# A change to a kernel

A Trainium2 kernel in Tile. Each change is traced through the code before it is run; then its result is given, and at the end why.

## The inputs

From the reference program:

~~~python
D_MODEL = 2048
BATCH = 1
SEQ = 1024
DEPTH = 1
DEC_BATCH = 1
DEC_SEQ = 64
PAST_LEN = 256
CHUNK = 64
N_META = 16
D_CONV_BR = 1024
CONV_A_W = 3
N_HEADS = 8
HEAD_DIM = 128
D_DELTA = N_HEADS * HEAD_DIM
D_QKV = 3 * D_DELTA
CONV_QKV_W = 4
D_MIX = D_CONV_BR + D_DELTA
PROJ_SIZES = (D_CONV_BR, D_CONV_BR, D_CONV_BR, D_CONV_BR, D_QKV, D_DELTA, N_HEADS, N_HEADS)
D_PROJ = sum(PROJ_SIZES)
PROJ_CUTS = [int(c) for c in np.cumsum(PROJ_SIZES)[:-1]]
EPS = 1e-6
kernel_name = "hymba_conv_gdn_stream_step"
_drawn_inputs = setup_inputs
def setup_inputs(seed: int = 0) -> dict:
    key = jax.random.key(seed)
    ks = jax.random.split(key, 16)
    f32 = jnp.float32
    nrm = jax.random.normal
    x_prompt = nrm(ks[0], (BATCH, SEQ, D_MODEL), f32)
    x_sample = nrm(ks[1], (DEC_BATCH, DEC_SEQ, D_MODEL), f32)
    state_conv_a = nrm(ks[2], (DEPTH, DEC_BATCH, CONV_A_W - 1, D_CONV_BR), f32)
    state_conv_qkv = nrm(ks[3], (DEPTH, DEC_BATCH, CONV_QKV_W - 1, D_QKV), f32)
    state_delta = 0.1 * nrm(ks[4], (DEPTH, DEC_BATCH, N_HEADS, HEAD_DIM, HEAD_DIM), f32)
    meta_tokens = nrm(ks[5], (N_META, D_MODEL), f32)
    norm_w = 1.0 + 0.02 * nrm(ks[6], (DEPTH, D_MODEL), f32)
    w_in = nrm(ks[7], (DEPTH, D_MODEL, D_PROJ), f32) * (D_MODEL ** -0.5)
    conv_a_w = nrm(ks[8], (DEPTH, CONV_A_W, D_CONV_BR), f32) * (CONV_A_W ** -0.5)
    conv_qkv_w = nrm(ks[9], (DEPTH, CONV_QKV_W, D_QKV), f32) * (CONV_QKV_W ** -0.5)
    a_log = jnp.log(jax.random.uniform(ks[10], (DEPTH, N_HEADS), f32, 1.0, 16.0))
    dt0 = jnp.exp(jax.random.uniform(ks[11], (DEPTH, N_HEADS), f32, math.log(1e-3), math.log(1e-1)))
    dt_bias = dt0 + jnp.log(-jnp.expm1(-dt0))
    o_norm_w = 1.0 + 0.02 * nrm(ks[12], (DEPTH, HEAD_DIM), f32)
    w_out = nrm(ks[13], (DEPTH, D_MIX, D_MODEL), f32) * (D_MIX ** -0.5)
    final_norm_w = 1.0 + 0.02 * nrm(ks[14], (D_MODEL,), f32)
    return {"x_prompt": x_prompt, "x_sample": x_sample,
            "state_conv_a": state_conv_a, "state_conv_qkv": state_conv_qkv, "state_delta": state_delta,
            "meta_tokens": meta_tokens, "norm_w": norm_w, "w_in": w_in, "conv_a_w": conv_a_w,
            "conv_qkv_w": conv_qkv_w, "a_log": a_log, "dt_bias": dt_bias, "o_norm_w": o_norm_w,
            "w_out": w_out, "final_norm_w": final_norm_w}
def setup_inputs(seed=0):
    import zlib
    import numpy as np
    out = dict(_drawn_inputs(seed))
    spreads = {}
    factors = {}
    for name, (base, spread) in spreads.items():
        noise = np.random.default_rng([zlib.crc32(name.encode()), seed]).standard_normal(out[name].shape)
        drawn = base * np.exp(spread * noise) if base else spread * noise
        out[name] = __import__('jax').numpy.asarray(drawn.astype(out[name].dtype))
    for name, factor in factors.items():
        out[name] = (out[name] * factor).astype(out[name].dtype)
    return out
~~~

## The kernel

This version passes the check below. Parts that the changes do not touch are left out, as marked.

~~~python
from collections import deque
from contextlib import ExitStack
import concourse.bass as bass
import concourse.tile as tile
from concourse import mybir
from concourse._compat import with_exitstack
F32 = mybir.dt.float32
F32R = mybir.dt.float32r
BF16 = mybir.dt.bfloat16
I32 = mybir.dt.int32
AF = mybir.ActivationFunctionType
ALU = mybir.AluOpType
PSUM = bass.MemoryType.PSUM
DRAM = bass.MemoryType.DRAM
P = 128
D = 2048
NK = D // P
NM = 16
NS = 64
NP_ = 1024
NH = 8
NCH = 9
NG = 3 * NH
EPS = 1e-6
BIG = 1e4
PIECES = ((0, 336), (336, 384), (720, 384))
PW = 384
KQ, QQ, VQ, ZQ = 0, 1, 2, 3
AB, AC, AX, AZ = 0, 1, 2, 3
# ... lines 30 to 33 left out
K_CW, K_CA, K_SQ, K_SA, K_NW, K_OW, K_AL, K_DT = 0, 96, 120, 192, 208, 224, 225, 233
NKP = 241
class Timed:
    def __init__(self, eng, clk, key, fixed, per):
        self._e, self._c, self._k, self._f, self._p = eng, clk, key, fixed, per
    def __getattr__(self, name):
        fn = getattr(self._e, name)
        def call(out, *a, **k):
            n = 1
            for d in out.shape[1:]:
                n *= d
            c = self._c
            c[self._k] = max(c[self._k], c["pe"]) + self._f + n * self._p
            return fn(out, *a, **k)
        return call
@with_exitstack
def hymba_kernel(ctx: ExitStack, tc: tile.TileContext, hT, x_prompt, x_sample, w_in, w_ba, w_out, cst1, cst2, par,
# ... lines 51 to 53 left out
    V = Timed(nc.vector, clk, "dve", 0.09, 0.00104)
    S = Timed(nc.scalar, clk, "act", 0.2, 0.00083)
    G, T, Q = nc.gpsimd, nc.tensor, nc.sync
    def mm(out, lhsT, rhs, start, stop):
        n = 1
        for d in rhs.shape[1:]:
            n *= d
        if lhsT.dtype == F32R:
            clk["pe"] += max(n / 2400 + 0.003, 0.107)
        else:
            clk["pe"] += 4 * max(n, lhsT.shape[1]) / 2400
        T.matmul(out, lhsT, rhs, start=start, stop=stop)
    def tr(out, in_, idn):
        clk["pe"] += 0.105
        T.transpose(out, in_, idn)
    dram = ctx.enter_context(tc.tile_pool(name="dram", bufs=1, space=DRAM))
    scr = [[[dram.tile([P, PW], F32, tag=f"s{h}{w}{p}", name=f"scr{h}{w}{p}") for p in range(3)] for w in range(4)]
           for h in range(NH)]
    yscr = [[dram.tile([P, PW], F32, tag=f"y{t}{p}", name=f"yscr{t}{p}") for p in range(3)] for t in range(16)]
    gscr = dram.tile([NH * NCH, P], F32, tag="gscr", name="gscr")
    e_in, e_out = ([dram.tile([1, 61952], F32, tag=f"{n}{i}", name=f"{n}{i}") for i in range(6)]
                   for n in ("e_in", "e_out"))
    knd, atd, qsd = ([dram.tile([P, 3, P], F32, tag=f"{n}{i}", name=f"{n}{i}") for i in range(NG)]
                     for n in ("knd", "atd", "qsd"))
    btd = [dram.tile([64, 3, 64], F32, tag=f"btd{i}", name=f"btd{i}") for i in range(NG)]
    kmd = [dram.tile([P, P], F32, tag=f"kmd{i}", name=f"kmd{i}") for i in range(NH)]
    def strided(t, dims):
        return bass.AP(t.tensor, t.offset, dims)
    def whole(t):
        return strided(t, [[416, P], [4448, 3], [1, P]])
    def blocks(t):
        return strided(t, [[4448, 12], [416, 32], [1, 32]])
    cpool = ctx.enter_context(tc.tile_pool(name="cpool", bufs=1))
    big = ctx.enter_context(tc.tile_pool(name="big", bufs=4))
    wpool = ctx.enter_context(tc.tile_pool(name="wpool", bufs=2))
    pj = ctx.enter_context(tc.tile_pool(name="pj", bufs=4, space=PSUM))
    mix = ctx.enter_context(ExitStack())
    cv = mix.enter_context(tc.tile_pool(name="cv", bufs=2))
    def const(shape, name, dt=F32):
        return cpool.tile(shape, dt, tag=name, name=name)
# ... lines 94 to 110 left out
    def rsqrt(y, t, v):
        V.tensor_scalar(t.bitcast(I32), v.bitcast(I32), 1, None, ALU.logical_shift_right)
        V.tensor_scalar(y.bitcast(I32), t.bitcast(I32), -1, 0x5F3759DF, ALU.mult, ALU.add)
        for _ in range(3):
            V.tensor_tensor(t, y, y, ALU.mult)
            V.scalar_tensor_tensor(t, t, -0.5, v, ALU.mult, ALU.mult)
            V.scalar_tensor_tensor(y, t, 1.5, y, ALU.add, ALU.mult)
    def rsqrt_of(pool, v, n, tag):
        y = pool.tile([P, n], F32, tag=tag + "y", name=tag + "y")
        t = pool.tile([P, n], F32, tag=tag + "t", name=tag + "t")
        rsqrt(y, t, v)
        return y
    big0 = big.tile([P, NK, 672], F32R, tag="big0", name="x0", bufs=1)
    xh, xl = [big0[:, :, 0:336]], [big0[:, :, 336:672]]
    raws = [big.tile([P, NK, PW], F32, tag="big", name=f"raw{p}") for p in (0, 1)]
    def x_tiles(p):
        for o, name in ((xh, "xh"), (xl, "xl")):
            o.append(big.tile([P, NK, PW], F32R, tag="big", name=f"{name}{p}"))
    x_tiles(1)
    convs = deque()
    gens = []
    done = set()
    state, scales, inv_done, pool_free = {}, {}, {}, [0.0]
    running = {}
    def step(it):
        try:
            d = next(it[1])
        except StopIteration:
            return False
        it[0] = max(clk.values()) + (d or 0.0)
        return True
    def pump():
        moved = True
        while moved:
            moved = False
            for k in list(running):
                if running[k][0] <= clk["pe"]:
                    moved = True
                    if not step(running[k]):
                        del running[k]
        while convs and clk["dve"] - clk["pe"] < 0.7:
            if not step(convs[0]):
                convs.popleft()
    def flush_convs():
        while convs:
            if not step(convs[0]):
                convs.popleft()
    class Weights:
        def __init__(self, specs, shape, *places):
            self.specs, self.shape, self.places = specs, shape, places
            self.bufs = [sum(p[2][i] for p in places) for i in range(2)]
            self.ahead = self.bufs[1]
            self.i = self.n_load = self.n_split = 0
            self.raw, self.out = deque(), deque()
        def room(self, i, kind, dt=F32R):
            pool, tag, bufs = self.places[i % len(self.places)]
            return pool.tile(self.shape, dt, tag=tag + kind, name="w" + kind, bufs=bufs[kind != "r"])
        def load(self):
            wr = self.room(self.n_load, "r", F32)
            Q.dma_start(wr, self.specs[self.n_load])
            self.raw.append(wr)
            self.n_load += 1
        def split(self):
            while self.n_load < min(self.n_split + self.bufs[0], len(self.specs)):
                self.load()
            wr = self.raw.popleft()
            wh = self.room(self.n_split, "h")
            S.copy(wh, wr)
            wl = self.room(self.n_split, "l")
            V.tensor_tensor(wl, wr, wh.bitcast(F32), ALU.subtract)
            self.out.append((wh, wl))
            self.n_split += 1
        def get(self):
            while self.n_split < min(self.i + self.ahead, len(self.specs)):
                self.split()
            self.i += 1
            return self.out.popleft()
    halo = {}
    def keep(w, src, i=0):
        t = cv.tile([P, 3], F32, tag=f"halo{w}{i}", name="halo", bufs=1)
        halo[w, i] = t[:, :src.shape[1]]
        V.tensor_copy(halo[w, i], src)
    def cvt(name, tag="raw"):
        return cv.tile([P, 387 if tag == "raw" else PW], F32, tag=tag, name=name,
                       bufs={"raw": 3, "acc": 2, "ac": 3}[tag])
    def taps(out, raw, n, w, width):
        V.tensor_scalar(out[:, :n], raw[:, 0:n], w[:, 0:1], None, ALU.mult)
        V.scalar_tensor_tensor(out[:, :n], raw[:, 1:1 + n], w[:, 1:2], out[:, :n], ALU.mult, ALU.add)
        yield
        for j in range(2, width):
            V.scalar_tensor_tensor(out[:, :n], raw[:, j:j + n], w[:, j:j + 1], out[:, :n], ALU.mult, ALU.add)
    def z_tile(h, p, ps):
        t = cvt("th")
        if p == 0:
            zr = cvt("zr")
            V.tensor_tensor(zr[:, :320], ps[:, 16:336], rs0[:, 16:336], ALU.mult)
            S.activation(t[:, :320], zr[:, :320], AF.Tanh, scale=0.5)
            yield
            o = cvt("zo", "acc")
            V.scalar_tensor_tensor(o[:, 0:64], t[:, 0:64], 1.0, zr[:, 0:64], ALU.add, ALU.mult)
            V.scalar_tensor_tensor(o[:, P:PW], t[:, 64:320], 1.0, zr[:, 64:320], ALU.add, ALU.mult)
            V.memset(o[:, 64:P], 0.0)
        else:
            o = cvt("zo", "acc")
            S.activation(t[:, :PW], ps[:, :PW], AF.Tanh, scale=0.5)
            V.scalar_tensor_tensor(o, t[:, :PW], 1.0, ps[:, :PW], ALU.add, ALU.mult)
            yield
        Q.dma_start(scr[h][ZQ][p], o)
        done.add((ZQ, h, p))
    def b_tile(h, w, p, ps):
        t24 = {QQ: 0, KQ: 8, VQ: 16}[w] + h
        raw = cvt("raw")
        if p == 0:
            n = 339
            m0 = 12 if w == QQ else 0
            V.tensor_tensor(raw[:, 86:342], ps[:, 80:336], rs0[:, 80:336], ALU.mult)
            V.tensor_tensor(raw[:, 3:67], ps[:, 16:80], rs0[:, 16:80], ALU.mult)
            V.tensor_tensor(raw[:, 70 + m0:86], ps[:, m0:16], rs0[:, m0:16], ALU.mult)
            V.tensor_copy(raw[:, 0:3], pk[:, K_SQ + 3 * t24:K_SQ + 3 * t24 + 3])
            V.memset(raw[:, 67:70 + m0], 0.0)
            V.tensor_copy(st_q[:, t24, 0, :], raw[:, 64:67])
            keep(w, raw[:, 339:342], h % 2)
        else:
            n = PW
            S.copy(raw[:, 3:387], ps[:, :PW])
            V.tensor_copy(raw[:, 0:3], halo[w, h % 2])
            if p == 2:
                V.tensor_copy(st_q[:, t24, 1, :], raw[:, 384:387])
            else:
                keep(w, raw[:, 384:387], h % 2)
        yield
        acc = cvt("acc", "acc")
        yield from taps(acc, raw, n, pk[:, K_CW + 4 * t24:K_CW + 4 * t24 + 4], 4)
        S.activation(raw[:, :n], acc[:, :n], AF.Tanh, scale=0.5)
        yield
        if p == 0:
            o = cvt("co", "acc")
            for d, s, m in ((0, 0, 64), (64, 67, 16), (P, 83, 256)):
                V.scalar_tensor_tensor(o[:, d:d + m], raw[:, s:s + m], 1.0, acc[:, s:s + m], ALU.add, ALU.mult)
            V.memset(o[:, 80:P], 0.0)
        else:
            o = acc
            V.scalar_tensor_tensor(o, raw[:, :PW], 1.0, acc, ALU.add, ALU.mult)
        Q.dma_start(scr[h][w][p], o)
        done.add((w, h, p))
    apc = {}
    def a_tile(j, w, p, ps):
        if w == AC:
            cs = cvt("cs", "ac")
            if p == 0:
                V.tensor_tensor(cs[:, 0:322], ps[:, 14:336], rs0[:, 14:336], ALU.mult)
            else:
                S.copy(cs, ps[:, :PW])
            apc[p] = cs
        elif w == AX:
            cs = apc[p]
            u = cvt("u")
            if p == 0:
                n = 322
                t = cvt("xt", "acc")
                V.tensor_tensor(t[:, 0:322], ps[:, 14:336], rs0[:, 14:336], ALU.mult)
                V.tensor_copy(u[:, 0:2], pk[:, K_SA + 2 * j:K_SA + 2 * j + 2])
                V.tensor_tensor(u[:, 2:66], t[:, 2:66], cs[:, 2:66], ALU.mult)
                V.tensor_tensor(u[:, 66:68], t[:, 0:2], cs[:, 0:2], ALU.mult)
                V.tensor_tensor(u[:, 68:324], t[:, 66:322], cs[:, 66:322], ALU.mult)
                V.tensor_copy(st_a[:, j, 0, :], u[:, 64:66])
                keep("a", u[:, 322:324], j % 2)
            else:
                n = PW
                V.tensor_tensor(u[:, 2:386], ps[:, :PW], cs, ALU.mult)
                V.tensor_copy(u[:, 0:2], halo["a", j % 2])
                if p == 2:
                    V.tensor_copy(st_a[:, j, 1, :], u[:, 384:386])
                else:
                    keep("a", u[:, 384:386], j % 2)
            yield
            yield from taps(cs, u, n, cah[:, 3 * j:3 * j + 3], 3)
        elif w == AZ:
            acc = apc[p]
            zr = cvt("za")
            if p == 0:
                V.tensor_tensor(zr[:, 0:320], ps[:, 16:336], rs0[:, 16:336], ALU.mult)
                yield
                t = cvt("th", "acc")
                S.activation(t[:, 0:320], zr[:, 0:320], AF.Tanh, scale=0.5)
                V.scalar_tensor_tensor(zr[:, 0:320], t[:, 0:320], 1.0, zr[:, 0:320], ALU.add, ALU.mult)
                V.tensor_tensor(acc[:, 0:64], zr[:, 0:64], acc[:, 0:64], ALU.mult)
                V.tensor_tensor(acc[:, 66:322], zr[:, 64:320], acc[:, 66:322], ALU.mult)
            else:
                S.activation(zr[:, :PW], ps[:, :PW], AF.Tanh, scale=0.5)
                V.scalar_tensor_tensor(zr[:, :PW], zr[:, :PW], 1.0, ps[:, :PW], ALU.add, ALU.mult)
                yield
                V.tensor_tensor(acc, zr[:, :PW], acc, ALU.mult)
        else:
            acc = apc.pop(p)
            y = cvt("ya", "raw")
            m = 320 if p == 0 else PW
            if p == 0:
                V.tensor_tensor(y[:, :m], ps[:, 16:336], rs0[:, 16:336], ALU.mult)
                yield
                V.tensor_tensor(y[:, :64], y[:, :64], acc[:, :64], ALU.mult)
                V.tensor_tensor(y[:, 64:m], y[:, 64:m], acc[:, 66:322], ALU.mult)
            else:
                V.tensor_tensor(y[:, :m], ps[:, :PW], acc, ALU.mult)
                yield
            Q.dma_start(yscr[j][p][:, :m], y[:, :m])
            done.add(("y", j, p))
        yield
    def post(kind, i, w, p, ps):
        if kind == "a":
            g = a_tile(i, w, p, ps)
        elif w == ZQ:
            g = z_tile(i, p, ps)
        else:
            g = b_tile(i, w, p, ps)
        it = [0.0, g]
        if step(it):
            convs.append(it)
    TILE0 = {("a", AB): 0, ("a", AC): 8, ("a", AX): 16, ("a", AZ): 24,
             ("b", QQ): 32, ("b", KQ): 40, ("b", VQ): 48, ("b", ZQ): 56}
    SKIP = {("a", AB): 16, ("a", AC): 14, ("a", AX): 14, ("a", AZ): 16,
            ("b", QQ): 12, ("b", KQ): 0, ("b", VQ): 0, ("b", ZQ): 16}
    ALLP = (0, 1, 2)
    AORD = (AC, AX, AZ, AB)
    jobs = [("a", j, w, (p,)) for p in ALLP for j in (0, 1) for w in AORD]
    NFIRST = len(jobs) // 3
# ... lines 337 to 341 left out
    YORD = [k for k in range(NK) if k not in (7, 15)] + [15, 7]
    stream = [None]
    def project(js, first=lambda k: None):
        ps = {}
        for j in js:
            for p in j[3]:
                ps[j[:3] + (p,)] = pj.tile([P, 512], F32, tag="pj", name=f"pj{p}")
# ... lines 349 to 362 left out
    def project_all(n):
        for _ in range(n):
            for key, ps in project([jobs.pop(0)]).items():
                post(*key, ps)
    with ExitStack() as pro:
        xs = pro.enter_context(tc.tile_pool(name="xs", bufs=1))
        pp = pro.enter_context(tc.tile_pool(name="pp", bufs=1, space=PSUM))
        one = xs.tile([P, P], F32, tag="one", name="one")
        V.memset(one, 1.0)
        W = stream[0] = Weights(chunks[:12 * NFIRST], [P, 4, P], (wpool, "w", (2, 2)), (xs, "p", (2, 2)))
        def x_load(o, p, k, n):
            a, m = PIECES[p]
            Q.dma_start(o[:, :, :m], hT[:, k:k + n, a:a + m])
        def x_pair(p, i):
            n = PIECES[p][1]
            if p < 2:
                return raws[p][:, 2 * i:2 * i + 2, :n]
            t = xs.tile([P, 2, PW], F32, tag="xr", name="xr", bufs=3)
            x_load(t, p, 2 * i, 2)
            return t
        def x_square(t, acc, i, eng):
            n = t.shape[2]
            d = acc if i == 0 else xs.tile([P, 2, PW], F32, tag="sq", name="sq", bufs=2)
            if eng is S:
                S.activation(d[:, :, :n], t, AF.Square)
            else:
                eng.tensor_tensor(d[:, :, :n], t, t, ALU.mult)
            if i:
                G.tensor_tensor(acc[:, :, :n], acc[:, :, :n], d[:, :, :n], ALU.add)
        def x_rstd(p, acc, out):
            n = PIECES[p][1]
            ps = pp.tile([P, 512], F32, tag="pp", name="ssx")
# ... lines 395 to 399 left out
            v = xs.tile([P, 3], F32, tag="v", name="v")
# ... lines 401 to 405 left out
            dg = xs.tile([P, 3, P], F32, tag="dg", name="dg")
# ... lines 407 to 409 left out
            ps = pp.tile([P, 512], F32, tag="pp", name="rsx")
# ... lines 411 to 414 left out
        def x_split(p, i, t):
            for j in range(2):
                k, n = 2 * i + j, t.shape[2]
                w = pk[:, K_NW + k:K_NW + k + 1]
                S.activation(xh[p][:, k, :n], t[:, j], AF.Copy, scale=w)
                V.scalar_tensor_tensor(xl[p][:, k, :n], t[:, j], w, xh[p][:, k, :n].bitcast(F32), ALU.mult,
                                       ALU.subtract)
        def x_later(p):
            acc = xs.tile([P, 2, PW], F32, tag="acc", name="sqa")
            ahead = deque()
            for i in range(NK):
# ... lines 426 to 432 left out
                if i == 8:
                    yield X_LAG[1]
                    rsb = xs.tile([P, PW], F32, tag="rsb", name="rsb")
# ... lines 436 to 442 left out
        X_LAG = (0.1, 2.6, 0.0, 3.4, 0.0, 1.8)
# ... lines 444 to 450 left out
        acc = xs.tile([P, 2, PW], F32, tag="acc", name="sqa")
        split = set()
        def first(kc):
            if kc in split:
                return
            split.add(kc)
            for i in (kc // 2, kc // 2 + 1):
                if i < 3:
                    x_square(x_pair(0, i), acc, i, G)
                x_split(0, i, x_pair(0, i))
        W.ahead = 1
        held = project([jobs.pop(0), jobs.pop(0)], first)
# ... lines 463 to 471 left out
        def posts(kc):
            if kc == 4:
                for key, ps in held.items():
                    post(*key, ps)
# ... lines 476 to 486 left out
    with ExitStack() as pro:
        xs = pro.enter_context(tc.tile_pool(name="gate", bufs=1))
        pp = pro.enter_context(tc.tile_pool(name="pg", bufs=2, space=PSUM))
        wb = xs.tile([P, NK, 16], F32, tag="wb", name="wb")
        Q.dma_start(wb, w_ba)
        project_all(1)
        wbs = xs.tile([P, NK, 32], F32R, tag="wbs", name="wbs")
        S.copy(wbs[:, :, 0:16], wb)
        V.tensor_tensor(wbs[:, :, 16:32], wb, wbs[:, :, 0:16].bitcast(F32), ALU.subtract)
        lg = xs.tile([32, NCH * P], F32, tag="lg", name="lg")
        V.memset(lg[:, 80:P], 0.0)
        for p in range(3):
            a, n = PIECES[p]
            ps = pj.tile([P, 512], F32, tag="pj", name="pjb")
            for k in range(NK):
                mm(ps[:32, :n], wbs[:, k, :], xh[p][:, k, :n], k == 0, False)
                mm(ps[:32, :n], wbs[:, k, :], xl[p][:, k, :n], False, k == NK - 1)
                pump()
            if p == 0:
                for d, s, m in ((0, 16, 64), (64, 0, 16), (P, 80, 256)):
                    V.tensor_tensor(lg[:, d:d + m], ps[:32, s:s + m], rs0[:32, s:s + m], ALU.mult)
            else:
                V.tensor_copy(lg[:, p * PW:(p + 1) * PW], ps[:32, :n])
        def gate():
            tl = xs.tile([P, NCH, 32], F32, tag="tl", name="tl")
            for c in range(NCH):
                tp = pp.tile([P, P], F32, tag="pp", name="tp")
                tr(tp[:, :32], lg[:, c * P:(c + 1) * P], ident[:32, :32])
                V.tensor_copy(tl[:, c, :], tp[:, :32])
                yield 0.0
            def t72(name):
                return xs.tile([P, NH, NCH], F32, tag=name, name=name)
            lb, la = t72("lb"), t72("la")
            for o, c0 in ((lb, 0), (la, 8)):
                V.tensor_tensor(o, tl[:, :, c0:c0 + 8].rearrange("p c h -> p h c"),
                                tl[:, :, 16 + c0:24 + c0].rearrange("p c h -> p h c"), ALU.add)
            th = t72("th")
            S.activation(th, lb, AF.Tanh, scale=0.5)
            V.tensor_scalar(hb, th, 0.25, 0.25, ALU.mult, ALU.add)
            V.tensor_scalar(nb, th, -0.5, -0.5, ALU.mult, ALU.add)
            V.tensor_tensor(la, la, pk[:, K_DT:K_DT + 8, None].to_broadcast([P, NH, NCH]), ALU.add)
            ab = t72("ab")
            S.activation(ab, la, AF.Abs)
            S.activation(ab, ab, AF.Exp, scale=-1.0)
            yield 0.3
            den, s1, s2, po = t72("den"), t72("s1"), t72("s2"), t72("po")
            V.tensor_scalar(den, ab, 2.0, None, ALU.add)
            V.reciprocal(den, den)
            V.tensor_tensor(s1, ab, den, ALU.mult)
            V.tensor_tensor(s2, s1, s1, ALU.mult)
            V.tensor_scalar(po, s2, 2.0 / 19, None, ALU.mult)
            yield 0.3
            for m in range(17, 1, -2):
                V.scalar_tensor_tensor(po, po, 2.0 / m, s2, ALU.add, ALU.mult)
            yield 0.5
            V.scalar_tensor_tensor(po, po, 2.0, s1, ALU.add, ALU.mult)
            V.scalar_tensor_tensor(po, la, 0.0, po, ALU.max, ALU.add)
            ea = xs.tile([P, 8], F32, tag="ea", name="ea")
            S.activation(ea, pk[:, K_AL:K_AL + 8], AF.Exp)
            V.tensor_scalar(ea, ea, -1.0, None, ALU.mult)
            g = t72("g")
            V.tensor_tensor(g, po, ea[:, :, None].to_broadcast([P, NH, NCH]), ALU.mult)
            c2 = xs.tile([P, NC2], F32, tag="c2", name="c2")
            Q.dma_start(c2, cst2)
            yield 2.8
            def summed(col, c0, c1):
                o = pp.tile([P, NH, NCH], F32, tag="pp", name="sm")
                mm(o[:, :, c0:c1], c2[:, col:col + P], g[:, :, c0:c1], True, True)
                return o[:, :, c0:c1]
            V.tensor_copy(gc[:, :, 0:1], summed(C_TRI0, 0, 1))
            V.tensor_copy(gc[:, :, 1:], summed(C_TRI, 1, NCH))
            gl, glm = t72("gl"), xs.tile([P, NH, 1], F32, tag="glm", name="glm")
            V.tensor_copy(gl[:, :, 0:1], summed(C_ONES, 0, 1))
            V.tensor_copy(glm, summed(C_ONEM, 0, 1))
            V.tensor_copy(gl[:, :, 1:], summed(C_ONE, 1, NCH))
            yield 0.3
            tp = pp.tile([P, P], F32, tag="pp", name="tp")
            tr(tp[:72, :], gc.rearrange("p h c -> p (h c)"), ident)
            gr = xs.tile([72, P], F32, tag="gr", name="gr")
            V.tensor_copy(gr, tp[:72, :])
            Q.dma_start(gscr, gr)
            yield 0.3
            S.activation(egl, gl, AF.Exp)
            V.tensor_copy(egs, egl[:, :, 0])
            eg = t72("eg")
            S.activation(eg, gc, AF.Exp)
            V.tensor_tensor(nbeg, eg, nb, ALU.mult)
            V.tensor_tensor(gl, gl, gc, ALU.subtract)
            V.tensor_scalar(gl, gl, 0.0, None, ALU.min)
            S.activation(kds, gl, AF.Exp)
            yield 0.3
            V.tensor_scalar(kds[:, :, 0], kds[:, :, 0], cst[:, C_RS:C_RS + 1], None, ALU.mult)
            V.tensor_tensor(glm, glm, gc[:, :, 0:1], ALU.subtract)
            V.tensor_scalar(glm, glm, 0.0, None, ALU.min)
            S.activation(kdm, glm[:, :, 0], AF.Exp)
            V.tensor_scalar(kdm, kdm, cst[:, C_RM:C_RM + 1], None, ALU.mult)
        running["gate"] = [0.0, gate()]
        project_all(1)
        while running:
            clk["pe"] += 0.5
            pump()
    done.add("gate")
    net = ExitStack()
    dn = net.enter_context(tc.tile_pool(name="dn", bufs=1))
    pd = net.enter_context(tc.tile_pool(name="pd", bufs=3, space=PSUM))
    po_ = net.enter_context(tc.tile_pool(name="po", bufs=1, space=PSUM))
    def tmp(name, tag, bufs, shape=(P, 3, P)):
        return dn.tile(list(shape), F32, tag=tag, name=name, bufs=bufs)
    def psd(name):
        return pd.tile([P, 4, P], F32, tag="pd", name=name)
    b32 = dn.tile([P, 3, P], F32, tag="b32", name="b32")
    b64 = dn.tile([P, 3, P], F32, tag="b64", name="b64")
    V.memset(b32, 0.0)
    V.memset(b64, 0.0)
    for e in e_out:
        Q.dma_start(whole(e), b32)
    def part(t, r, c, n):
        return bass.AP(t.tensor, t.offset + 416 * r + c, [[416, n], [4448, 3], [1, n]])
    def dn_front(h, p):
        f = 3 * h + p
        kq = tmp("kq", "kq", 1, (P, 3, 2, P))
        for i, w in ((0, KQ), (1, QQ)):
            Q.dma_start(kq[:, :, i, :], scr[h][w][p].rearrange("p (c t) -> p c t", t=P))
        gr = tmp("gr", "gr", 1)
        r0 = h * NCH + 3 * p
        Q.dma_start(gr, gscr[None, r0:r0 + 3, :].to_broadcast([P, 3, P]))
        yield 2.1
        c3 = slice(3 * p, 3 * p + 3)
        ss = dn.tile([P, 6], F32, tag="ss", name="ss", bufs=2)
        jk = dn.tile([P, P], BF16, tag="jk", name="jk")
        pq_ = psd("psq")
        for c in range(3):
            tr(pq_[:, c, :], kq[:, c, 1, :], ident)
        for c in range(3):
            S.activation(jk, pq_[:, c, :], AF.Square, accum_out=ss[:, 3 + c:4 + c])
        yield 0.0
        pk_ = psd("psk")
        for c in range(3):
            tr(pk_[:, c, :], kq[:, c, 0, :], ident)
        for c in range(3):
            S.activation(jk, pk_[:, c, :], AF.Square, accum_out=ss[:, c:c + 1])
        V.tensor_scalar(ss, ss, 4 * EPS, None, ALU.add)
        rq = rsqrt_of(dn, ss, 6, "rq")
        cq = scales[f] = dn.tile([P, 12], F32, tag="cq", name="cq", bufs=6)
        V.tensor_scalar(cq[:, 0:3], rq[:, 3:6], float(P) ** -0.5, None, ALU.mult)
        V.tensor_tensor(cq[:, 3:6], hb[:, h, c3], rq[:, 0:3], ALU.mult)
        V.tensor_tensor(rq[:, 3:6], rq[:, 0:3], rq[:, 0:3], ALU.mult)
        V.tensor_tensor(cq[:, 6:9], nbeg[:, h, c3], rq[:, 3:6], ALU.mult)
        V.tensor_tensor(cq[:, 9:12], nb[:, h, c3], rq[:, 3:6], ALU.mult)
        kn = tmp("kn", "kn", 1)
        V.tensor_tensor(kn, pk_[:, 0:3, :], kds[:, h, c3, None].to_broadcast([P, 3, P]), ALU.mult)
        Q.dma_start(knd[f], kn)
        if p == 0:
            km = dn.tile([P, P], F32, tag="km", name="km")
            V.tensor_scalar(km, pk_[:, 0, :], kdm[:, h:h + 1], None, ALU.mult)
            Q.dma_start(kmd[h], km)
        yield 0.0
        bm = tmp("bm", "bm", 1)
        for c in range(3):
            cc = 3 * p + c
            V.scalar_tensor_tensor(bm[:, c, :], gr[:, c, :], gc[:, h, cc:cc + 1], cst[:, C_MS:C_MS + P], ALU.subtract,
                                   ALU.max)
        S.activation(bm, bm, AF.Exp, scale=-1.0)
        at = tmp("at", "at", 1)
        for c in range(3):
            cc = 3 * p + c
            V.scalar_tensor_tensor(at[:, c, :], gr[:, c, :], gc[:, h, cc:cc + 1], cst[:, C_MT:C_MT + P], ALU.subtract,
                                   ALU.min)
        S.activation(at, at, AF.Exp)
        S.activation(gr, gr, AF.Exp)
        if p == 0:
            V.memset(bm[64:P, 0, 0:64], 0.0)
            V.memset(at[0:64, 0, 64:P], 0.0)
        yield 0.0
        bt = tmp("bt", "bt", 1, (64, 3, 64))
        for c in range(3):
            pm = psd("psm")
            mm(pm[:, 0:2, :], kq[:, c, 0, :], kq[:, c, :, :], True, True)
            V.scalar_tensor_tensor(bm[:, c, :], pm[:, 0, :], cq[:, 9 + c:10 + c], bm[:, c, :], ALU.mult, ALU.mult)
            V.tensor_tensor(bt[:, c, :], pm[0:64, 0, 64:P], at[0:64, c, 64:P], ALU.mult)
            V.tensor_tensor(at[:, c, :], pm[:, 1, :], at[:, c, :], ALU.mult)
            yield 0.0
        V.tensor_tensor(kq[:, :, 1, :], kq[:, :, 1, :], gr, ALU.mult)
        yield 0.2
        Q.dma_start(whole(e_in[f % 6]), bm)
        Q.dma_start(btd[f], bt)
        Q.dma_start(atd[f], at)
        Q.dma_start(qsd[f], kq[:, :, 1, :])
    def inverse(g):
        eT = dn.tile([24, 32, 32], F32, tag="eT", name="eT")
        sl = [(2 * g + i) % 6 for i in range(2)]
        for i, e in enumerate(sl):
            G.dma_start(eT[12 * i:12 * i + 12], blocks(e_in[e]))
        G.memset(eT.rearrange("m a b -> m (a b)")[:, 0:1024:33], 1.0)
        tm = dn.tile([24, 240], F32, tag="tm", name="tm")
        for j in range(1, 31):
            n = 31 - j
            t = tm[:, 0:n * j].rearrange("m (i r) -> m i r", r=j)
            G.tensor_tensor(t, eT[:, j + 1:32, j:j + 1].to_broadcast([24, n, j]),
                            eT[:, j:j + 1, 0:j].to_broadcast([24, n, j]), ALU.mult)
            G.tensor_tensor(eT[:, j + 1:32, 0:j], eT[:, j + 1:32, 0:j], t, ALU.add)
        for i, e in enumerate(sl):
            G.dma_start(blocks(e_out[e]), eT[12 * i:12 * i + 12])
        pool_free[0] = inv_done[g] = max(clk["pe"] + EL[0], pool_free[0]) + EL[1]
    EL = (5.0, 40.0)
    def dn_fronts():
        for f in range(NG):
            h, p = divmod(f, 3)
            while f % 2 == 0 and f - backs[0] > 4:
                yield 1.0
            while not {(KQ, h, p), (QQ, h, p)} <= done:
                yield 1.0
            yield from dn_front(h, p)
            if f % 2:
                inverse(f // 2)
    def dn_backs():
        for f in range(NG):
            h, p = divmod(f, 3)
            while f // 2 not in inv_done or not {(VQ, h, p), (ZQ, h, p)} <= done:
                yield 1.0
            if inv_done[f // 2] > clk["pe"]:
                yield inv_done[f // 2] - max(clk.values())
            yield from dn_back(h, p)
            backs[0] += 1
    def dn_back(h, p):
# ... lines 712 to 724 left out
        if p == 0:
            km = dn.tile([P, P], F32, tag="kmb", name="km")
            Q.dma_start(km, kmd[h])
            s = dn.tile([P, P], F32, tag="s", name="s0", bufs=2)
            Q.dma_start(s, s_delta[h])
            state[h] = s
        at = tmp("at", "atb", 1)
        Q.dma_start(at, atd[f])
        Q.dma_start(kq[:, :, 1, :], qsd[f])
        yield 2.5
        ti = tmp("ti", "ti", 1)
        V.transpose(ti.rearrange("p c t -> p (c t)"), tn.rearrange("p c t -> p (c t)"))
        yield 0.3
        px = psd("psx")
        for c in range(3):
            mm(px[:, c, :], b32[:, c, :], ti[:, c, :], True, True)
        x = tmp("x", "tb", 2)
        S.copy(x, px[:, 0:3, :])
        yield 0.3
        py = psd("psy")
        for c in range(3):
            mm(py[:, c, :], tn[:, c, :], x[:, c, :], True, True)
        V.tensor_tensor(ti, ti, py[:, 0:3, :], ALU.add)
        pv = psd("psv")
        for c in range(3):
            tr(pv[:, c, :], vT[:, c, :], ident)
        vb = tmp("vb", "vb", 1)
        V.tensor_tensor(vb, pv[:, 0:3, :], cq[:, 3:6, None].to_broadcast([P, 3, P]), ALU.mult)
        zg = tmp("zg", "tb", 2)
        Q.dma_start(zg.rearrange("p c t -> p (c t)"), scr[h][ZQ][p])
        yield 0.3
        po = po_.tile([P, 4, P], F32, tag="po", name="po")
        for c in range(3):
            cc = 3 * p + c
            s = state[h]
            pr = psd("psr")
            r = dn.tile([P, P], F32, tag="u", name="r", bufs=2)
            if cc == 0:
                mm(pr[0:64, 0, :], kq[:, c, 0, 0:64], s, True, True)
                V.tensor_copy(r[64:128], vb[64:128, 0, :])
                V.scalar_tensor_tensor(r[0:64], pr[0:64, 0, :], cq[0:64, 6:7], vb[0:64, 0, :], ALU.mult, ALU.add)
            else:
                mm(pr[:, 0, :], kq[:, c, 0, :], s, True, True)
                V.scalar_tensor_tensor(r, pr[:, 0, :], cq[:, 6 + c:7 + c], vb[:, c, :], ALU.mult, ALU.add)
            yield 0.25
            pu = psd("psu")
            mm(pu[:, 0, :], ti[:, c, :], r, True, True)
            u = dn.tile([P, P], F32, tag="u1", name="u1", bufs=1)
            S.copy(u, pu[:, 0, :])
            yield 1.05
            pu = psd("psu")
            mm(pu[:, 0, :], b64[:, c, :], u, True, True)
            V.scalar_tensor_tensor(r[64:128], pu[64:128, 0, :], cq[64:128, 9 + c:10 + c], r[64:128], ALU.mult,
                                   ALU.add)
            yield 0.25
            pu = psd("psu")
            mm(pu[:, 0, :], ti[:, c, :], r, True, True)
            u = dn.tile([P, P], F32, tag="u", name="u", bufs=2)
            S.copy(u, pu[:, 0, :])
            yield 1.05
            pn = psd("psn")
            mm(pn[:, 0, :], kn[:, c, :], u, True, True)
            if cc == 0:
                mm(pn[:, 1, :], km, u, True, True)
            sn = dn.tile([P, P], F32, tag="s", name="sn", bufs=2)
            if cc == 0:
                so = dn.tile([P, P], F32, tag="u", name="so", bufs=2)
                V.scalar_tensor_tensor(so, s, egs[:, h:h + 1], pn[:, 0, :], ALU.mult, ALU.add)
                Q.dma_start(o_ds[h], so)
                S.copy(sn, pn[:, 1, :])
            else:
                V.scalar_tensor_tensor(sn, s, egl[:, h, cc:cc + 1], pn[:, 0, :], ALU.mult, ALU.add)
            mm(po[:, c, :], at[:, c, :], u, True, False)
            mm(po[:, c, :], kq[:, c, 1, :], s, False, True)
            state[h] = sn
            yield 0.2
        if p == 2:
            Q.dma_start(o_dp[h], state[h])
        ss = dn.tile([P, 3], F32, tag="so2", name="so2", bufs=2)
        jk = dn.tile([P, P], BF16, tag="jk", name="jk")
        for c in range(3):
            S.activation(jk, po[:, c, :], AF.Square, accum_out=ss[:, c:c + 1])
        V.tensor_tensor(ss, ss, cq[:, 0:3], ALU.mult)
        V.scalar_tensor_tensor(ss, ss, 1.0 / P, cq[:, 0:3], ALU.mult, ALU.mult)
        V.tensor_scalar(ss, ss, EPS, None, ALU.add)
        ro = rsqrt_of(dn, ss, 3, "ro")
        V.tensor_tensor(ro, ro, cq[:, 0:3], ALU.mult)
        on = tmp("on", "tb", 2)
        V.tensor_tensor(on, po[:, 0:3, :], ro[:, :, None].to_broadcast([P, 3, P]), ALU.mult)
        yield 3.2
        pot = psd("pot")
        for c in range(3):
            tr(pot[:, c, :], on[:, c, :], ident)
        V.scalar_tensor_tensor(zg, pot[:, 0:3, :], owh, zg, ALU.mult, ALU.mult)
        if p == 0:
            Q.dma_start(yscr[8 + h][0][:, 0:64], zg[:, 0, 0:64])
            Q.dma_start(yscr[8 + h][0][:, 64:320], zg[:, 1:3, :].rearrange("p c t -> p (c t)"))
        else:
            Q.dma_start(yscr[8 + h][p], zg.rearrange("p c t -> p (c t)"))
        done.add(("y", 8 + h, p))
    backs = [0]
    running["front"] = [0.0, dn_fronts()]
    running["back"] = [0.0, dn_backs()]
    project_all(len(jobs) - 12)
    ys, hres = {}, {}
    rows = [[(NS, x_sample, y_s) if 3 * p + t == 0 else
             (P, x_prompt[(3 * p + t - 1) * P:(3 * p + t) * P, :], y_p[(3 * p + t - 1) * P:(3 * p + t) * P, :])
             for t in range(3)] for p in range(3)]
    def y_tiles(p):
        if p == 1:
            y0, yh = None, big.tile([P, NK, PW], F32R, tag="big", name="yh1")
        else:
            y0 = big.tile([P, NK, 672], F32R, tag="big0", name=f"yh{p}", bufs=1)
            yh, yl = y0[:, :, 0:PW], y0[:, :, 256:640]
        if p:
            yl = big.tile([P, NK, PW], F32R, tag="big", name=f"yl{p}")
        ys[p] = (yh, yl, y0)
    def y_loads(p, order, room, depth):
        m = 320 if p == 0 else PW
        ahead = deque()
        for i, k in enumerate(order):
            while len(ahead) < depth and i + len(ahead) < NK:
                j = order[i + len(ahead)]
                while ("y", j, p) not in done:
                    yield 1.0
                yr = room()
                Q.dma_start(yr[:, :m], yscr[j][p][:, :m])
                ahead.append(yr)
            if i == 0:
                yield 2.5
            yr = ahead.popleft()
            yh, yl, _ = ys[p]
            if p == 0:
                S.copy(yh[:, k, 0:64], yr[:, 0:64])
                S.copy(yh[:, k, P:PW], yr[:, 64:320])
                V.tensor_tensor(yh[:, k, 64:P], yr[:, 0:64], yh[:, k, 0:64].bitcast(F32), ALU.subtract)
                V.tensor_tensor(yl[:, k, P:PW], yr[:, 64:320], yh[:, k, P:PW].bitcast(F32), ALU.subtract)
            else:
                S.copy(yh[:, k, :], yr)
                V.tensor_tensor(yl[:, k, :], yr, yh[:, k, :].bitcast(F32), ALU.subtract)
            ready[p] += 1
            yield 0.1
    ready = [0, 0, 0]
    def h_tile(p):
        hres[p] = big.tile([P, 3, D], F32, tag="big", name=f"hres{p}")
    def h_load(p, t, n):
        ns = slice(n * 512, (n + 1) * 512)
        r, src, _ = rows[p][t]
        Q.dma_start(hres[p][:r, t, ns], src[:, ns])
    def products(o, p, t, k, wh, wl, first, last):
        yh, yl = ys[p][:2]
        ts = slice(t * P, (t + 1) * P)
        mm(o, yh[:, k, ts], wh, first, False)
        if p or t:
            mm(o, yl[:, k, ts], wh, False, False)
        mm(o, yh[:, k, ts], wl, False, last)
    def block(p, n, weights, order):
        pool = pj if n % 2 else pj2
        ps = [pool.tile([P, 512], F32, tag="pj", name=f"po{t}") for t in range(3)]
        for i, k in enumerate(order):
            wh, wl = weights(i)
            for t in range(3):
                products(ps[t], p, t, k, wh, wl, i == 0, i == NK - 1)
            if i in (4, 7, 10):
                h_load(p, i // 3 - 1, n)
            pump()
        return ps
    project_all(len(jobs) - 1)
    while running:
        clk["pe"] += 0.5
        pump()
    net.close()
    ob = ctx.enter_context(tc.tile_pool(name="ob", bufs=1, side="right"))
    pj2 = ctx.enter_context(tc.tile_pool(name="pj2", bufs=4, space=PSUM))
    W = Weights([w_out[n, k] for p in range(3) for n in range(4) for k in (range(NK) if p or n else YORD)
                 if p < 2 or n < 3], [P, 512], (ob, "wo", (5, 4)))
    yroom = lambda: ob.tile([P, PW], F32, tag="yr", name="yr", bufs=3)
    y0 = [0.0, y_loads(0, YORD, yroom, 3)]
    step(y0)
    for _ in range(5):
        W.load()
    project_all(1)
    y_tiles(0)
    h_tile(0)
    def late(i):
        return W.get()
    def first_weights(i):
        while ready[0] < min(i + 2, NK):
            step(y0)
        return W.get()
    ps0 = block(0, 0, first_weights, YORD)
    flush_convs()
    Q.dma_start(o_cq, st_q)
    Q.dma_start(o_ca, st_a)
    mix.close()
    of = ctx.enter_context(tc.tile_pool(name="of", bufs=1))
    fw = of.tile([P, D], F32, tag="fw", name="fw")
    def evac(p, t, n, ps, ssq):
        ns = slice(n * 512, (n + 1) * 512)
        r, hr = rows[p][t][0], hres[p]
        if r == NS:
            sl = of.tile([NS, 512], F32, tag="sl", name="sl")
            S.copy(sl, ps[NS:P, :])
            V.tensor_tensor(hr[:NS, t, ns], ps[:NS, :], hr[:NS, t, ns], ALU.add)
            V.tensor_tensor(hr[:NS, t, ns], hr[:NS, t, ns], sl, ALU.add)
        else:
            V.tensor_tensor(hr[:, t, ns], ps, hr[:, t, ns], ALU.add)
        jk = of.tile([P, 512], BF16, tag="jk", name="jk")
        S.activation(jk[:r], hr[:r, t, ns], AF.Square, accum_out=ssq[:r, t, n:n + 1])
    def finish(p, t, ssq, spread=0):
        r, _, dst = rows[p][t]
        hr = hres[p]
        sv = of.tile([P, 1], F32, tag="sv", name="sv", bufs=2)
        if r < P:
            V.memset(sv, 1.0)
        V.tensor_reduce(sv[:r], ssq[:r, t, :], mybir.AxisListType.X, ALU.add)
        V.tensor_scalar(sv, sv, 1.0 / D, EPS, ALU.mult, ALU.add)
        ri = rsqrt_of(of, sv, 1, "rf")
        yield FIN
        for n in range(4):
            ns = slice(n * 512, (n + 1) * 512)
            o = hr[:r, t, ns]
            if n < spread:
                S.activation(o, o, AF.Copy, scale=ri[:r])
                G.tensor_tensor(o, o, fw[:r, ns], ALU.mult)
            else:
                V.scalar_tensor_tensor(o, o, ri[:r], fw[:r, ns], ALU.mult, ALU.mult)
            (nc.scalar if n % 2 else Q).dma_start(dst[:, ns], o)
            yield FIN
    FIN = 0.6
    last = []
    def after(p, ssq):
        for t in range(3):
            yield from finish(p, t, ssq)
        if p == 0:
            y_tiles(2)
            yield from y_loads(2, range(NK), yroom, 3)
        else:
            y0 = ys[2][2]
            wa = big.tile([P, 12, 512], F32R, tag="big", name="wa")
            wb = big.tile([P, 12, 512], F32R, tag="big", name="wb")
            for k in range(NK):
                wr = ob.tile([P, 512], F32, tag="wq", name="wq", bufs=2)
                Q.dma_start(wr, w_out[3, k])
                if k < 12:
                    wh, wl, v = wa[:, k, :], wb[:, k, :], wr
                else:
                    wh, wl = [y0[:, j:j + 2, 384:640] for j in (2 * (k - 12), 2 * (k - 12) + 8)]
                    v = wr.rearrange("p (a b) -> p a b", a=2)
                yield 2.5
                S.copy(wh, v)
                V.tensor_tensor(wl, v, wh.bitcast(F32), ALU.subtract)
                last.append((wh, wl))
                yield 1.0
    for p in range(3):
        ssq = of.tile([P, 3, 4], F32, tag="ssq", name="ssq", bufs=2)
        if p == 0:
            y_tiles(1)
            h_tile(1)
            running["y1"] = [0.0, y_loads(1, range(NK), yroom, 3)]
            Q.dma_start(fw, fnw[None, :].to_broadcast([P, D]))
        elif p == 2:
            h_tile(2)
        for n in range(4):
            if p == 2 and n == 3:
                while running:
                    clk["pe"] += 0.5
                    pump()
                for t in range(3):
                    h_load(p, t, n)
                for t in range(3):
                    ps = pj.tile([P, 512], F32, tag="pj", name=f"po{t}")
# ... lines 997 to 1019 left out
    same = (seg[:, None] == seg[None, :]) & (seg[:, None] < 2)
# ... lines 1021 to 1034 left out
def kernel(**inputs):
# ... lines 1036 to 1039 left out
    def cols(v, n):
        v = v.reshape(-1, n, P)
        return np.ascontiguousarray(v.transpose(2, 1, 0)).reshape(P, -1)
# ... lines 1043 to 1059 left out
    for name, v in ins.items():
        v = np.ascontiguousarray(v)
        arrays[f"in_{name}"] = v
        args.append(nc.dram_tensor(f"in_{name}", v.shape, mybir.dt.from_np(v.dtype), kind="ExternalInput").ap())
    for name, shape in outs:
        args.append(nc.dram_tensor(f"out_{name}", shape, F32, kind="ExternalOutput").ap())
    with tile.TileContext(nc) as tc:
        with tc.manual_schedule(engines={mybir.EngineType.DVE}):
            hymba_kernel(tc, *args)
    r = run_bass_kernel_spmd(nc, [arrays], core_ids=[0]).results[0]
# ... lines 1070 to 1076 left out
~~~

## The check

Each version is built for the chip and then run in the instruction-level simulator with its race detector on. The run must end, and the outputs must be finite and agree with the reference within bounds. A version can fail by a data race, a semaphore race, a deadlock, NaN or inf, wrong values, a read of memory that it has not written, or a refusal by the build. The simulator fills memory that was never written with NaN and refuses most reads of bytes that still belong to an earlier tile. Tile gives a tile its slot at its first write; tiles of one tag take their slots in the order in which the code first writes them, while other ready work may be reordered; a deadlock over slots is found when the kernel is built. The race detector takes semaphore waits and drains, with what follows from them, as order. Queue order serves between TensorE's matmuls and transposes, except in the row-tile case below; on another engine it does not order a compute instruction's write after an earlier compute instruction's read, whatever the distance. It also counts as data races, when nothing orders them, two engines on one PSUM bank and 32-partition quadrant, reads included; two matmuls from different row tiles of one tiling mode into one bank and quadrant; and two Pool instructions in which different Q7 cores both read or both write the same 16 partitions, the cores being counted from each operand's start partition. A wait on an engine's compute instruction covers its earlier compute instructions. Most reads of SBUF or PSUM bytes last written under another tensor's name are refused, padding included.

## Change 1, to the kernel above

~~~diff
--- before.py
+++ after.py
@@ -214,9 +214,10 @@
             o = cvt("zo", "acc")
             S.activation(t[:, :PW], ps[:, :PW], AF.Tanh, scale=0.5)
             V.scalar_tensor_tensor(o, t[:, :PW], 1.0, ps[:, :PW], ALU.add, ALU.mult)
-            yield
         Q.dma_start(scr[h][ZQ][p], o)
         done.add((ZQ, h, p))
+        if p:
+            yield
     def b_tile(h, w, p, ps):
         t24 = {QQ: 0, KQ: 8, VQ: 16}[w] + h
         raw = cvt("raw")
@@ -587,6 +588,7 @@
             pump()
     done.add("gate")
     net = ExitStack()
+    net.enter_context(tc.manual_schedule(engines={mybir.EngineType.SP}))
     dn = net.enter_context(tc.tile_pool(name="dn", bufs=1))
     pd = net.enter_context(tc.tile_pool(name="pd", bufs=3, space=PSUM))
     po_ = net.enter_context(tc.tile_pool(name="po", bufs=1, space=PSUM))
~~~

### Trace

1. Hunks.
 - `z_tile`: for p > 0 the `yield` between the write of `o` (tag "acc", 2 slots) and `Q.dma_start(scr[h][ZQ][p], o)` moves behind the DMA and `done.add`. p == 0 keeps its own `yield`.
 - `net.enter_context(tc.manual_schedule(engines={mybir.EngineType.SP}))`: SP instructions traced until `net.close()` keep code order. It is entered before `dn`, `pd`, `po_`, so it leaves after them. No shape, bank or tag changes.

2. `z_tile` as a generator. For p = 1, the first `step` in `post` runs the Tanh, the product, the DMA and `done.add`, then reaches `if p: yield`; the item joins `convs` and its second step ends it. For p = 0, step one stops after the Tanh; step two writes `o`, zeros `o[:, 64:P]`, sends it and ends. Both branches still write all 384 columns of `o` before the DMA.

3. Does the earlier `done.add((ZQ, h, p))` let `dn_back` read early? Its `Q.dma_start(zg..., scr[h][ZQ][p])` is traced after the store to the same DRAM tile, so Tile puts a semaphore wait between them. The Trainium skill says queue order alone does not order two such DMAs; here the wait does. `ps` is now fully read in step one, as before.

4. Can strict SP order close a slot cycle? That needs a tile whose first write, in code order, precedes the last use of the tile it replaces, with an SP instruction on the way. Three z pieces posted together: z0 takes raw slots for `zr` and `th`; z1 writes `th`, `o1`, sends `o1`; z2 writes `th`, `o2`, sends `o2`; then z0's second step writes `o0`, a third "acc" tile. It waits for `o1`'s DMA, which now stands earlier on SP than `o0`'s. With the old `yield` that DMA would have stood after `o0`'s, a cycle under this schedule; the first hunk removes it.

5. "acc" beside `b_tile`: only the head of `convs` runs past its first step. With b0 holding `acc`, a z piece writes and sends `o1`, then `o2`; `co` then waits on a DMA already earlier on SP. The next b piece waits on the stores of `acc`/`co`, also earlier. No cycle.

6. "raw", 3 slots: AB with p > 0 still sends `y` after a `yield`. Three AB pieces fill three slots: y0, y1, y2. Does a fourth raw tile come before their DMAs? Where the next job is AC, its `cs` uses tag "ac"; AX then takes raw. A job's matmuls span microseconds with repeated `pump()` calls, and the remaining work of y1 and y2 is a DMA each behind y0, in FIFO order. Queued b, AX and AZ tiles release raw only by later DVE work, so piling up there would already stop the in-order DVE. The later job list is partly left out, so this stays a small possibility, not a finding.

7. Weight loads. `split` loads to `n_split + bufs[0]` before taking the oldest raw weight: with 4 raw slots in all, at n_split = 10 loads reach 13, and load 13 reuses the slot of split 9, traced earlier. `get` at i splits to i + ahead - 1, after the matmuls of i - 1 were traced. SP never waits on later code.

8. Fronts and backs. Front f's `kq` and `gr` reuse one slot each; the last uses by front f - 1, `qsd` and the product with `gr`, precede. For f = 4 with `backs[0]` = 0, fronts 4 and 5 run, six `cq` tiles; f = 6 needs `backs[0]` ≥ 2. `e_out[f % 6]` for 6 and 7 replaces 0 and 1, already read. At f = 23 the same bound holds. "tb": `zg` is loaded after `x`'s last matmul. `s0` follows the previous head's `o_dp` store. Some of `dn_back` is left out.

9. SP waiting on Pool: loads of `e_out` follow `inverse(g)` in code, whose `e_in` stores are earlier on SP. Pool needs no later SP instruction. `pd` tiles do not live across a `yield`, so they add no back edge. A tile still queued at `net.close()` sends its DMA later, outside the ordered region.

10. Weighing. No new operand or unwritten read appears, and DRAM hazards keep tracked waits. The riskiest place is the "acc" slot of z0's `o0` under ordered SP, closed by `Q.dma_start(scr[h][ZQ][p], o)` standing before `if p: yield`. The residual risk is a slot deadlock around `ya` or unseen lines. A pass is forecast.

Verdict before the run: it passes the check (chance of passing: 82 in 100).

### Result

The version passed the check.

## Why change 1 passed

A near version deadlocked:

~~~text
DeadlockException: Deadlock detected!
Tile hres0_19868 (needed by I-19992, InstDMACopy from kernel.py::875) is waiting for a slot of tag 'big' of pool 'big' (bufs=4); all of that tag's slots are held by xh1_354, xh2_1520, xl1_355, xl2_1521.
Tile zo_3967 (needed by I-3968, InstTensorScalarPtr from kernel.py::47) is waiting for a slot of tag 'acc' of pool 'cv' (bufs=2); all of that tag's slots are held by zo_3927, zo_3931.
If the tiles on a line above must be live at the same time, raise bufs= for their tag or give some of them another tag.
  line 1069, in kernel: with tile.TileContext(nc) as tc:
~~~

From that version to this one:

~~~diff
--- before.py
+++ after.py
@@ -215,7 +215,8 @@
             S.activation(t[:, :PW], ps[:, :PW], AF.Tanh, scale=0.5)
             V.scalar_tensor_tensor(o, t[:, :PW], 1.0, ps[:, :PW], ALU.add, ALU.mult)
-            yield
         Q.dma_start(scr[h][ZQ][p], o)
         done.add((ZQ, h, p))
+        if p:
+            yield
     def b_tile(h, w, p, ps):
         t24 = {QQ: 0, KQ: 8, VQ: 16}[w] + h
@@ -588,4 +589,5 @@
     done.add("gate")
     net = ExitStack()
+    net.enter_context(tc.manual_schedule(engines={mybir.EngineType.SP}))
     dn = net.enter_context(tc.tile_pool(name="dn", bufs=1))
     pd = net.enter_context(tc.tile_pool(name="pd", bufs=3, space=PSUM))
@@ -826,6 +828,4 @@
     running["front"] = [0.0, dn_fronts()]
     running["back"] = [0.0, dn_backs()]
-    spo = ExitStack()
-    spo.enter_context(tc.manual_schedule(engines={mybir.EngineType.SP}))
     project_all(len(jobs) - 12)
     ys, hres = {}, {}
@@ -896,5 +896,4 @@
         clk["pe"] += 0.5
         pump()
-    spo.close()
     net.close()
     ob = ctx.enter_context(tc.tile_pool(name="ob", bufs=1, side="right"))
~~~

The place most easily broken is the two-slot tag "acc" once SP must keep code order. In `z_tile`, p > 0 writes `o` in its first step, while p = 0 writes its `o` only after its own `yield`. DVE was already in code order.

In the near version the `yield` stood before `Q.dma_start(scr[h][ZQ][p], o)` for p > 0. Two pieces could therefore hold both slots with their stores still to be traced. The message shows both slots held: `zo_3967` waits in pool `cv` (bufs=2) for slots held by `zo_3927` and `zo_3931`. I-3968 is an InstTensorScalarPtr numbered directly after its tile, which fits the p = 0 product; for p > 0 the Tanh comes between. `convs` is worked from its head, so with the p = 0 piece ahead its store precedes the other two on ordered SP. That store waits for I-3968, I-3968 waits for a slot, and the slot waits for a later store.

Both versions order SP over `project_all(len(jobs) - 12)`, so that schedule alone does not explain the difference. The deciding line is the store now traced before `if p:` `yield`: each p > 0 slot's release stands earlier on SP than the next `o`. The `hres0` line for tag 'big' is likely a consequence, since projections behind the stuck DVE keep `xh1` and its like alive.

The rule about slots at first write comes from the check's text, the waiting tile and the holders from the message, and the order of the stores from the code.

On a chip. No chip run of this version is shown, and a pass in the simulator leaves that open.

The trace in hindsight. Step 4 decided it: it names the third "acc" tile, the two stores and the cycle that the old `yield` makes, which fits the waiting tile and the two holders in the near version's message.



The recounts hold: fronts 4 and 5 run with `backs[0]` at 0, giving six `cq` tiles, and f = 6 needs 2.

Step 4's three z pieces posted together rest on the partly left-out job list. Step 7's four raw slots come from the printed prologue `Weights`; the one used under ordered SP is left out. The back's `kq`, which bears on step 8, and step 9's `e_out` loads also lie in left-out lines.

The pass settles step 6's doubt over `ya`: this build has no slot deadlock there.

To carry over. When a DMA queue is put into code order, check for each small tag that the store freeing a slot is traced before the next first write that needs the slot, in particular across generator `yield`s.
